# A change to a kernel

A Trainium2 kernel in raw Bass. Each change is traced through the code before it is run; then its result is given, and at the end why.

## The inputs

From the reference program:

~~~python
D_MODEL = 1024
BATCH = 1
SEQ = 512
DEPTH = 1
DEC_BATCH = 8
DEC_SEQ = 8
PAST_LEN = 4096
PAGE_SIZE = 128
N_BRANCH = 4
BR_WIDTH = D_MODEL // 2
SGU_GROUPS = 4
SGU_CHUNK = 128
SGU_GDIM = BR_WIDTH // SGU_GROUPS
LRU_HEADS = 4
LRU_HDIM = BR_WIDTH // LRU_HEADS
CONV_W = 4
LRU_C = 8.0
POOL_WINDOWS = (2, 4, 8, 16)
POOL_GROUPS = len(POOL_WINDOWS)
POOL_GDIM = BR_WIDTH // POOL_GROUPS
POOL_BUF = max(POOL_WINDOWS) - 1
HG_HEADS = 4
HG_DK = BR_WIDTH // HG_HEADS
HG_DV = BR_WIDTH // HG_HEADS
HG_CHUNK = 64
N_MEM = 256
X_HEADS = 4
X_HDIM = D_MODEL // X_HEADS
N_EXPERTS = 16
N_GROUPS = 4
EXPERTS_PER_GROUP = N_EXPERTS // N_GROUPS
TOP_K = 2
D_EXPERT = D_MODEL // 2
DN_ALPHA = (2 * DEPTH) ** 0.25
DN_BETA = (8 * DEPTH) ** -0.25
LN_EPS = 1e-5
RMS_EPS = 1e-6
SPLIT_POINTS = tuple(BR_WIDTH * k for k in range(1, 10))
IN_WIDTH = 9 * BR_WIDTH + N_BRANCH * D_MODEL
kernel_name = 'hybrid_gated_sgu_rglru_pool_hgrn2_moe_step'
~~~

The reference program's inputs, by name, type and shape:

~~~text
x_prompt: float32 [1, 512, 1024]
x_sample: float32 [8, 8, 1024]
mem_prompt: float32 [1, 256, 1024]
cache_mem_k: float32 [1, 8, 256, 4, 256]
cache_mem_v: float32 [1, 8, 256, 4, 256]
state_conv: float32 [1, 8, 3, 512]
state_rglru: float32 [1, 8, 512]
state_pool: float32 [1, 8, 15, 512]
state_hgrn: float32 [1, 8, 4, 128, 128]
ln_in_g: float32 [1024]
ln_in_b: float32 [1024]
w_in: float32 [1, 1024, 8704]
b_in: float32 [1, 8704]
sgu_ln_g: float32 [1, 512]
sgu_ln_b: float32 [1, 512]
sgu_w: float32 [1, 4, 128, 128]
sgu_b: float32 [1, 4, 128]
conv_w: float32 [1, 4, 512]
conv_b: float32 [1, 512]
lru_wr: float32 [1, 4, 128, 128]
lru_br: float32 [1, 512]
lru_wi: float32 [1, 4, 128, 128]
lru_bi: float32 [1, 512]
lru_lambda: float32 [1, 512]
pool_w: float32 [1, 4, 128, 128]
pool_b: float32 [1, 512]
pool_scale: float32 [1, 512]
hgrn_lb: float32 [1, 512]
hgrn_norm_g: float32 [1, 128]
w_branch: float32 [1, 4, 512, 1024]
w_out: float32 [1, 1024, 1024]
x_wq: float32 [1, 1024, 1024]
x_wk: float32 [1, 1024, 1024]
x_wv: float32 [1, 1024, 1024]
x_wo: float32 [1, 1024, 1024]
ln_g: float32 [1, 3, 1024]
ln_b: float32 [1, 3, 1024]
router_w: float32 [1024, 16]
router_b: float32 [16]
e_wg: float32 [1, 16, 1024, 512]
e_wu: float32 [1, 16, 1024, 512]
e_wd: float32 [1, 16, 512, 1024]
~~~

## The kernel

This version passes the check below. Parts that the changes do not touch are left out, as marked.

~~~python
from contextlib import ExitStack
import numpy as np
import concourse.bass as bass
from concourse import mybir
F32 = mybir.dt.float32
I32 = mybir.dt.int32
ALU = mybir.AluOpType
ACT = mybir.ActivationFunctionType
AX = mybir.AxisListType.X
D = 1024
W = 512
TP = 512
NSEQ, LSEQ = 8, 8
TS = NSEQ * LSEQ
T = TP + TS
P = 128
KD = D // P
KW = W // P
TILES = [P] * (TP // P) + [TS]
NT = len(TILES)
HALF = T // 2
PP = HALF * 2 - TP
PH = HALF - PP
NMEM, XH, XD = 256, 4, 256
NE, NG, EPG, DE = 16, 4, 4, 512
ALPHA = 2.0 ** 0.25
LN_EPS, RMS_EPS = 1e-5, 1e-6
CONV_W, POOL_BUF = 4, 15
# ... lines 29 to 36 left out
GU, GV, GY, GX, GC, GQ, GF, GI, GO, GZ = range(10)
# ... lines 38 to 41 left out
PAR_NG = PAR_PS + 4
PAR_N = PAR_NG + 1
C_ID, C_ONE, C_TRI, C_STRI, C_MASK = 0, 128, 256, 384, 512
# ... lines 45 to 48 left out
C_N = C_RC + 4 * 16
# ... lines 50 to 72 left out
def psum_schedule():
    uses, count = {}, [0] * 8
    def add(name, bank):
        uses[name] = (bank, count[bank])
        count[bank] += 1
    turn = {"low": 0, "high": 0}
    def low(name):
        add(name, turn["low"] % 4)
        turn["low"] += 1
# ... lines 82 to 94 stand in the diff
            merge_base = merge_base or list(count)
# ... lines 96 to 102 stand in the diff
    for t in range(NT):
        low(f"mix{t}a")
        low(f"mix{t}b")
        high(f"yT{t}a")
        high(f"yT{t}b")
# ... lines 108 to 135 left out
    return uses, merge_base, moe_base
def z_units():
    out = [("go", h) for h in range(KW)] + [(g, j) for j in range(KW) for g in ("xb", "c")]
    out += [(g, j) for j in range(KW) for g in ("yg", "u")] + [("v", t) for t in range(NT)]
    return out
def mixer_steps():
# ... lines 142 to 147 stand in the diff
    total = sum(weight.get(step[1], 1) for step in own)
    count, done = len(rest), 0
    for step in own:
        steps.append(step)
# ... lines 152 to 156 left out
        for _ in range(count):
# ... lines 158 to 183 left out
    for j in range(KW):
        steps.append(("sgu", "product", j))
        merge(1)
        steps.append(("sgu", "out", j))
# ... lines 188 to 194 stand in the diff
        what, h = step[1], step[2]
        if what == "keys":
            return [f"kdT{h}", f"kdS{h}"]
        if what == "state":
            return [f"U{h}", f"US{h}a", f"US{h}b"]
        if what == "diag":
            return [f"L{h}d", f"M{h}d"]
        if what.startswith("lev"):
            n = int(what[3:]) - 1
            if 0 <= n < len(LEVELS):
                return [f"L{h}{n}"] + ([f"M{h}{n}"] if LEVELS[n] <= 4 else [])
            return []
        if what == "out":
            return [f"OP{h}", f"OS{h}"]
        if what == "norm":
            return [f"SP{h}", f"SS{h}"]
        return []
    if step[0] == "states":
        return ["oc", "op", "oq"]
    if step[1] != "product":
# ... lines 215 to 227 stand in the diff
    plan += [(f"wq{c}", 1, f"q{c}3") for c in range(4)]
    plan += [(f"wx{c}", 1, f"att{NT - 1}{'ab'[c // 2]}") for c in range(4)]
    landed, out = [0] * RING, []
    for n, (name, dmas, last) in enumerate(plan):
# ... lines 232 to 236 left out
def trunk(nc, x_p, x_s, mem, ck, cv, st_conv, st_h, st_pool, st_hg, ln_in_g, ln_in_b, w_in, b_in, sgu_g, sgu_b_ln,
# ... lines 238 to 240 left out
    uses, merge_base, moe_base = psum_schedule()
    steps = mixer_steps()
    chunks, first_merge, landed_all = weight_plan()
# ... lines 244 to 248 left out
    with ExitStack() as ctx:
        base = 16512
        def place(name, at, shape, dtype=F32):
            size = int(np.prod(shape[1:]))
            assert base + 4 * (at + size) <= 229344, name
            return nc.alloc_sbuf_tensor_at(name, shape, dtype, offset=base + 4 * at, align_bytes=4)
        def sem(name):
            return ctx.enter_context(nc.semaphore(name))
        ring = place("ring", 0, [P, RING, SLOT])
        xT = place("xT", 12288, [P, KD, T])
# ... lines 259 to 264 left out
        lng = place("lng", 35840, [P, D])
        lnb = place("lnb", 36864, [P, D])
        s_old = place("s_old", 35840, [P, NSEQ, P])
        s_new = place("s_new", 36864, [P, NSEQ, P])
        cst = place("cst", 37888, [P, C_N])
        pc = place("pc", 40520, [P, 120])
# ... lines 271 to 273 left out
        swT = place("swT", 42176, [P, KW, P])
        sbT = place("sbT", 42688, [P, KW, TS])
        x_tok = place("x_tok", 42944, [P, NT, D])
# ... lines 277 to 282 left out
        xpad = place("xpad", 48704, [P, KW, 3 + TP + NSEQ * (3 + LSEQ)])
# ... lines 284 to 286 left out
        pst = place("pst", 52652, [P, KW, NSEQ * POOL_BUF])
        h0 = place("h0", 53132, [P, KW, NSEQ])
        mem_tok = place("mem_tok", 16896, [P, 2, D])
        memT = place("memT", 18944, [P, KD, NMEM])
        par = place("par", 20992, [P, P])
        raw_pool = place("raw_pool", 21120, [P, W])
        raw_conv = place("raw_conv", 21632, [P, W])
# ... lines 294 to 301 stand in the diff
        csum = place("csum", 42944 + 1422, [P, 2, POOL_BUF + TP + NSEQ * (POOL_BUF + LSEQ)])
        sgu_rows = place("sgu_rows", 51116, [P, W])
        sg_g = place("sg_g", 35840, [P, W])
        sg_b = place("sg_b", 36352, [P, W])
        gate = place("gate", 33280, [P, 2, HALF])
# ... lines 307 to 342 left out
        bank = [ctx.enter_context(nc.psum_tensor(f"bank{b}", [P, 512], F32)) for b in range(8)]
        full = [sem(f"bank{b}_full") for b in range(8)]
        free = [sem(f"bank{b}_free") for b in range(8)]
        passed = sem("loop_wait_passed")
        landed = [sem(f"ring{k}_landed") for k in range(RING)]
        def acquire(eng, name):
            b, n = uses[name]
            if n:
                eng.wait_ge(free[b], n)
            return bank[b], full[b]
        def loop_wait(eng, semaphore, value):
            eng.wait_ge(semaphore, value)
            eng.sem_inc(passed, 1)
        def plain_wait(eng, semaphore, value):
            eng.wait_ge(semaphore, value)
        def tiles_used(eng):
            eng.wait_ge(rt_eid, 1)
# ... lines 360 to 365 left out
        def arrived(eng, name):
            b, n = uses[name]
            eng.wait_ge(full[b], n + 1)
            return bank[b], free[b]
# ... lines 370 to 375 stand in the diff
        x0_stored, kv_stored, out_stored = sem("x0_stored"), sem("memory_kv_stored"), sem("outputs_stored")
        biased = sem("token_major_biased")
        hg_ln, hg_b, hg_e, hg_d, hg_k, hg_kd = (sem("hgrn_log"), sem("hgrn_cumulated"), sem("hgrn_decay"),
                                                sem("hgrn_tail_log"), sem("hgrn_tail"), sem("hgrn_keys"))
        hg_vm, hg_sub, hg_exp, hg_x, hg_att, hg_rs, hg_done = (
            sem("hgrn_values_masked"), sem("hgrn_level_log"), sem("hgrn_level_decay"), sem("hgrn_level_scaled"),
            sem("hgrn_scores"), sem("hgrn_rms"), sem("hgrn_head_done"))
        hg_snew, hg_stored = sem("hgrn_states_new"), sem("hgrn_states_stored")
        pl_pad, pl_d = sem("pool_padded"), sem("pool_differences")
        lr_c0, lr_y, lr_u, lr_l = sem("lru_abs"), sem("lru_exp"), sem("lru_one_plus"), sem("lru_ln")
        lr_xc, lr_a, lr_m, lr_s, lr_done = (sem("lru_conv"), sem("lru_decay"), sem("lru_square"), sem("lru_root"),
                                            sem("lru_head_done"))
        v_normed, st_cols, sgu_done = sem("spatial_values_normed"), sem("state_columns"), sem("sgu_done")
        mer_add = sem("merge_added")
        b_in_rows = b_in.rearrange("a (c p) -> (a c) p", p=P)
        win = w_in.rearrange("a (k p) n -> p (a k) n", p=P)
        def w1024(w, c):
            return w[0].rearrange("(k p) n -> p k n", p=P)[:, :, 256 * c:256 * c + 256]
        def slot_k8(k):
            return ring[:, k, :].rearrange("p (k n) -> p k n", k=KD)
# ... lines 396 to 399 left out
        table_rest = sem("table_past_tiles_zeroed")
        k_landed, v_landed = ([sem(f"memory_{x}{n}_landed") for n in range(2)] for x in ("keys", "values"))
        att_max, att_prob = sem("scores_max"), sem("probabilities")
        x2_stored, rt_landed, rt_logit, rt_chosen, rt_slots, rt_eid = (
            sem("x2_stored"), sem("router_inputs_landed"), sem("router_scores"), sem("experts_chosen"),
            sem("slots_written"), sem("tile_experts"))
        hot_ready, xg_idx, xg_landed = sem("slot_table_one_hots"), sem("gather_index"), [sem("rows0_gathered"), sem("rows1_gathered")]
        ys_stored, yab_landed = [sem("expert_rows0_stored"), sem("expert_rows1_stored")], [sem("pair0_gathered"), sem("pair1_gathered")]
        landed_hi = [sem(f"ring{k}_landed") for k in range(RING, 2 * RING)]
        mlanded = landed + landed_hi
        combined = sem("expert_rows_combined")
        rows_filled = sem("unused_tiles_filled")
        PAR_LOADS, RAW_LOADS, SMALL_LOADS = 9, 4 + NSEQ, 3
# ... lines 413 to 419 stand in the diff
                    if last is None:
                        i, k = divmod(n - RING - first_merge, 6)
                        u = MERGE_LAST[k]
                        b = 2 + u % 2
                        sp.wait_ge(full[b], merge_base[b] + 8 * i + u // 2 + 1)
                    else:
                        b, use = uses[last]
                        sp.wait_ge(full[b], use + 1)
            def load(n, parts):
# ... lines 429 to 462 stand in the diff
                if k % 3 == 0:
                    src = w_branch[0, bass.ds(br, 1), :, (k // 3) * 512:(k // 3) * 512 + 512]
                    return slot_k4(s), src.rearrange("a (k p) n -> p (a k) n", p=P)
                c = (k // 3) * 2 + k % 3 - 1
                return slot_k8(s), win[:, :, bass.ds(GZ * W + br * D + 256 * c, 256)]
# ... lines 468 to 471 left out
            with sp.Fori(PEEL + 1, 4) as i:
                for k in range(6):
                    u = MERGE_LAST[k]
                    b = 2 + u % 2
                    loop_wait(sp, full[b], i * 8 + (merge_base[b] - 8 + u // 2 + 1))
                    dst, src = merge_parts(3 - i, k)
                    sp.dma_start(dst, src).then_inc(landed[(first_merge + k) % RING], 16)
# ... lines 479 to 493 left out
            for u in range(2):
# ... lines 495 to 497 left out
                for k in range(6):
# ... lines 499 to 501 left out
                    dst, src = expert_parts(e, u, k)
                    sp.dma_start(dst, src).then_inc(mlanded[6 * u + k], 16)
            used = tiles_used(sp)
            with sp.Fori(1, MOE_T // 2) as i:
                for u in range(2):
                    with sp.If(i * 2 + u < used):
                        e = sp.value_load(eid[0:1, bass.ds(i * 2 + u, 1)], min_val=0, max_val=NE - 1)
                        for k in range(6):
                            b = chunk_bank[k]
                            loop_wait(sp, full[b], i * 2 + (moe_base[b] + u - 1))
                            dst, src = expert_parts(e, u, k)
                            sp.dma_start(dst, src).then_inc(mlanded[6 * u + k], 16)
        @block.scalar
        def _(act):
# ... lines 516 to 520 left out
            def copy_out(name, dst, cols, rows=P):
                ps, fr = arrived(act, name)
                act.activation(dst, ps[0:rows, cols[0]:cols[1]] if len(dst.shape) == 2 else
# ... lines 524 to 561 stand in the diff
                b = pc[:, col:col + 1]
                fn = {"yg": ACT.Gelu_apprx_tanh, "q": ACT.Silu, "go": ACT.Silu}.get(g, ACT.Identity)
                at = half * HALF
                if g == "xb":
                    if half == 0:
                        act.activation(xpad[:, j, 3:3 + HALF], ps[:, 0:HALF], fn, bias=b).then_inc(fr, 1)
                    else:
                        act.activation(xpad[:, j, 3 + HALF:3 + TP], ps[:, 0:PH], fn, bias=b)
# ... lines 570 to 578 stand in the diff
                        act.wait_ge(hg_done, h)
                    else:
                        act.wait_ge(x0_stored, 16 * NT)
                    f = f_all[:, h]
                    for half in range(2):
# ... lines 584 to 606 left out
                elif what == "norm":
                    for name, a, b in ((f"SP{h}", 0, TP), (f"SS{h}", TP, T)):
                        ps, fr = arrived(act, name)
                        act.activation(tmp[:, 4, a:b], ps[:, 0:b - a], ACT.Ln, bias=small[:, 32:33],
                                       scale=1.0 / P).then_inc(fr, 1)
# ... lines 612 to 620 stand in the diff
                    act.activation(tmp[:, 1], tmp[:, 1], ACT.Sqrt).then_inc(lr_s, 1)
                if what != "sigmoids":
                    return
# ... lines 624 to 630 left out
                for name, row, dst in ((f"rp{j}", PAR_BR, 1), (f"ip{j}", PAR_BI, 2)):
                    ps, fr = arrived(act, name)
                    act.activation(tmp[:, dst, 0:TP], ps[:, :], ACT.Sigmoid, bias=pc[:, row + j:row + j + 1]).then_inc(fr, 1)
                ps, fr = arrived(act, f"rs{j}")
                act.activation(tmp[:, 1, TP:T], ps[:, 0:TS], ACT.Sigmoid, bias=pc[:, PAR_BR + j:PAR_BR + j + 1])
                act.activation(tmp[:, 2, TP:T], ps[:, TS:2 * TS], ACT.Sigmoid,
                               bias=pc[:, PAR_BI + j:PAR_BI + j + 1]).then_inc(fr, 1)
# ... lines 638 to 641 left out
                act.activation(tmp[:, 1], tmp[:, 1], ACT.Tanh, scale=pc[:, 113 + j:114 + j]).then_inc(lr_a, 1)
            def merge_unit(wait, i, u):
                d = (u // 4) * 2 + (u % 4) // 2
                b = u % 2
                wait(act, full[b], i * 8 + (merge_base[b] + u // 2 + 1))
                wait(act, free[2 + b], i * 8 + (merge_base[2 + b] + u // 2))
# ... lines 648 to 656 stand in the diff
                    lru(step[1], step[2])
                elif step[0] == "merge":
                    if step == ("merge", 0, 0):
# ... lines 660 to 686 left out
            for item in range(ITEMS + 1):
# ... lines 688 to 692 left out
                if item < ITEMS:
                    rows, _, kset, _ = attention_item(item)
# ... lines 695 to 717 left out
            with act.Fori(0, MOE_T // 2) as i:
                for u in range(2):
                    with act.If(i * 2 + u < used):
# ... lines 721 to 725 left out
                        act.activation(hT[:, u], bank[4][:, :].rearrange("p (a b) -> p a b", a=4), ACT.Copy).then_inc(free[4], 1)
                        loop_wait(act, full[5], i * 2 + (moe_base[5] + u + 1))
                        loop_wait(act, ys_stored[u], i * 16 + 16)
                        act.activation(y_out[:, u, 0:512], bank[5][:, :], ACT.Copy).then_inc(free[5], 1)
                        loop_wait(act, free[5], i * 2 + (moe_base[5] + u + 1))
                        loop_wait(act, free[6], i * 2 + (moe_base[6] + u + 1))
# ... lines 732 to 737 left out
        def _(pe):
            ident = cst[:, C_ID:C_ID + P]
            def mm(out, lhsT, rhs, start, stop):
                return pe.matmul(out, lhsT, rhs, start=start, stop=stop)
            def released(name):
                b, n = uses[name]
                pe.wait_ge(free[b], n + 1)
            def arrived_chunk(name):
                slot, value = chunk[name]
# ... lines 747 to 752 stand in the diff
                for e in range(2):
                    for m2 in range(2):
                        c = 2 * k + e
                        m = pe.transpose(ps[:, 256 * e + P * m2:256 * e + P * m2 + P], mem_tok[:, m2, P * c:P * c + P], ident)
# ... lines 757 to 770 stand in the diff
            pe.transpose(ps[:, 0:PAR_N], par[0:PAR_N, :], ident[0:PAR_N, 0:PAR_N]).then_inc(fu, 1)
            pe.wait_ge(ld_raw, 16 * RAW_LOADS)
            ps, fu = acquire(pe, "pst")
            for j in range(KW):
                m = pe.transpose(ps[:, 120 * j:120 * j + 120], raw_pool[0:120, P * j:P * j + P], ident[0:120, 0:120])
# ... lines 776 to 782 left out
            ps, fu = acquire(pe, "sgw")
            for j in range(KW):
                m = pe.transpose(ps[:, P * j:P * j + P], raw_sw[:, j, :], ident)
            m.then_inc(fu, 1)
            ps, fu = acquire(pe, "wbd")
# ... lines 788 to 829 stand in the diff
                    pe.wait_ge(hg_kd, h + 1)
                    ps, fu = acquire(pe, f"kdT{h}")
                    for c in range(4):
                        m = pe.transpose(ps[:, P * c:P * c + P], tmp[:, 4, P * c:P * c + P], ident)
                    m.then_inc(fu, 1)
                    ps, fu = acquire(pe, f"kdS{h}")
                    pe.transpose(ps[0:TS, 0:P], tmp[:, 4, TP:T], ident).then_inc(fu, 1)
                elif what == "state":
# ... lines 838 to 845 left out
                    for s in range(2):
# ... lines 847 to 849 left out
                        mm(ps[:, :], kdT[0:TS, 4, :], rhs, True, True).then_inc(fu, 1)
# ... lines 851 to 887 left out
            def level(name, sname, left, right):
# ... lines 889 to 892 left out
                if sname:
                    ps, fu = acquire(pe, sname)
                    mm(ps[0:TS, 0:TS], left[:, TP:T], right[:, TP:T], True, True).then_inc(fu, 1)
            def both(weights, x, names):
                ps, fu = acquire(pe, names[0])
                mm(ps[:, :], weights, x[:, 0:TP], True, True).then_inc(fu, 1)
                ps, fu = acquire(pe, names[1])
                mm(ps[:, 0:TS], weights, x[:, TP:T], True, True).then_inc(fu, 1)
            def merge_unit(wait, i, u):
                d, half, gk, pk = (u // 4) * 2 + (u % 4) // 2, u % 2, (1, 2, 4, 5)[u // 4], (0, 3)[u // 8]
# ... lines 903 to 905 left out
                wait(pe, free[half], i * 8 + (merge_base[half] + u // 2))
                g_w = slot_k8((first_merge + gk) % RING)
                for k in range(KD):
                    m = mm(bank[half][:, 0:HALF], g_w[:, k, P * (d % 2):P * (d % 2) + P],
                           xT[:, k, half * HALF:half * HALF + HALF], k == 0, k == KD - 1)
                m.then_inc(full[half], 1)
                wait(pe, free[2 + half], i * 8 + (merge_base[2 + half] + u // 2))
                p_w = slot_k4((first_merge + pk) % RING)
                for k in range(KW):
# ... lines 915 to 923 stand in the diff
                    if step[2] == 0:
                        if step[1] == 0:
                            pe.wait_ge(hg_done, KW)
# ... lines 927 to 971 left out
            def token_major(name, x, w, t):
                rows = TILES[t]
                for s in range(2):
                    ps, fu = acquire(pe, f"{name}{t}{'ab'[s]}")
                    for c in range(2):
                        slot = arrived_chunk(f"{w}{2 * s + c}")
# ... lines 978 to 989 left out
            for c in range(4):
                slot = arrived_chunk(f"wq{c}")
# ... lines 992 to 1013 left out
            for item in range(ITEMS + 1):
                if item < ITEMS:
                    rows, at, kset, fresh = attention_item(item)
# ... lines 1017 to 1032 left out
                if item:
                    it = item - 1
                    rows, at, kset, fresh = attention_item(it)
# ... lines 1036 to 1039 left out
                    for s in range(2):
                        ps, fu = acquire(pe, f"PT{it}{'ab'[s]}")
                        for e in range(4):
                            h, m2 = 2 * s + e // 2, e % 2
# ... lines 1044 to 1133 left out
        def _(dve):
# ... lines 1135 to 1139 left out
            def released(name):
                b, n = uses[name]
                dve.wait_ge(free[b], n + 1)
# ... lines 1143 to 1162 left out
            def norm_tiles(get, g, b, done, before=None):
                first = n_ln[0]
                for t in range(NT + 1):
                    if t < NT:
                        if before:
                            before(t)
# ... lines 1169 to 1177 stand in the diff
                b, e1, x2, kk, e4, x5 = (tmp[:, n] for n in range(6))
                q, qe, f = q_all[:, h], f_all[:, h], f_all[:, h]
                bs = b[:, TP:T].rearrange("p (a c) -> p a c", c=LSEQ)
                bp = b[:, 0:TP].rearrange("p (a c) -> p a c", c=P)
                if what == "prep":
                    dve.wait_ge(hg_ln, h + 1)
                    link(dve.scalar_tensor_tensor(x2, f, 0.0, e4, ALU.min, ALU.subtract))
                    dve.tensor_tensor_scan(b, cst[:, C_RH:C_RH + T], x2, 0.0, ALU.mult, ALU.add).then_inc(hg_b, 1)
# ... lines 1186 to 1235 left out
                elif what.startswith("lev"):
                    n = int(what[3:])
                    if n < len(LEVELS):
                        step, size = LEVELS[n], (T if LEVELS[n] <= 4 else TP)
                        src = b[:, 0:size].rearrange("p (a u c) -> p a u c", u=2, c=step)
                        dst = (e1 if n % 2 == 0 else e4)[:, 0:size].rearrange("p (a u c) -> p a u c", u=2, c=step)
# ... lines 1242 to 1288 left out
            def pool(what, j):
# ... lines 1290 to 1299 left out
                src = c
                for n in range(j + 1):
                    h = 1 << n
                    lo = 2 * h - 1
                    dst = csum[:, n % 2, :]
                    link(dve.tensor_tensor(dst[:, lo:], src[:, lo:], src[:, lo - h:LP + NSEQ * LS - h], ALU.add))
                    src = dst
# ... lines 1307 to 1410 left out
            def merge_unit(wait, i, u, first=False, second=False):
                d, half = (u // 4) * 2 + (u % 4) // 2, u % 2
# ... lines 1413 to 1441 left out
            def freed(name, ins):
                b, n = uses[name]
                ins.then_inc(free[b], 1)
                dve.wait_ge(free[b], n + 1)
            def residual(name, t):
                rows = TILES[t]
                for s in range(2):
                    ps, _ = arrived(dve, f"{name}{t}{'ab'[s]}")
                    x = x_tok[0:rows, t, 512 * s:512 * s + 512]
# ... lines 1451 to 1457 stand in the diff
            for item in range(ITEMS + 1):
                if item < ITEMS:
                    rows = attention_item(item)[0]
                    m, p = smx[0:rows, item % 2, :], prob[item % 2][0:rows]
                    for s in range(2):
                        ps, _ = arrived(dve, f"S{item}{'ab'[s]}")
                        link(dve.tensor_reduce(m[:, 2 * s:2 * s + 2], ps[0:rows, :].rearrange("p (a c) -> p a c", a=2), AX, ALU.max))
                    dve.tensor_scalar(m[:, 0:4], m[:, 0:4], -XD ** -0.5, None, ALU.mult).then_inc(att_max, 1)
                if item:
                    r, at, _, _ = attention_item(item - 1)
# ... lines 1468 to 1472 left out
                if item < ITEMS:
# ... lines 1474 to 1476 left out
                    dve.tensor_tensor(p, p, m[:, 8:12].unsqueeze(2).to_broadcast([rows, XH, NMEM]), ALU.mult).then_inc(att_prob, 1)
# ... lines 1478 to 1512 left out
            link(dve.tensor_reduce(col["m2"], by(arr["scratch"], 4), AX, ALU.max))
# ... lines 1514 to 1542 left out
            slot = by(arr["slot"], NE)
# ... lines 1544 to 1550 left out
            link(dve.tensor_tensor(arr["slot"], arr["slot"], arr["chosen"], ALU.mult))
# ... lines 1552 to 1586 left out
            with dve.Fori(0, MOE_T // 2) as i:
                for u in range(2):
                    with dve.If(i * 2 + u < used):
# ... lines 1590 to 1593 left out
                        dve.tensor_copy(xgT[:, 1 - u, 4:8, :], bank[3][:, :].rearrange("p (a b) -> p a b", a=4)).then_inc(free[3], 1)
                        loop_wait(dve, full[6], i * 2 + (moe_base[6] + u + 1))
                        loop_wait(dve, ys_stored[u], i * 16 + 16)
                        dve.tensor_copy(y_out[:, u, 512:1024], bank[6][:, :]).then_inc(free[6], 1)
# ... lines 1598 to 1608 left out
            norm_tiles(tile_of, lng, lnb, ln_out, combine)
        @block.gpsimd
        def _(pool):
            def rows_of(ap):
# ... lines 1613 to 1621 stand in the diff
            pool.memset(small[:, 32:33], RMS_EPS).then_inc(zeroed, 1)
            pool.memset(small[:, 33:34], 1.0).then_inc(zeroed, 1)
            pool.memset(xpad[:, :, 0:3], 0.0).then_inc(zeroed, 1)
            at = 0
            for src in (b_in_rows, conv_w[0].rearrange("k (c p) -> (k c) p", p=P),
                        *(v.rearrange("a (c p) -> (a c) p", p=P) for v in (conv_b, lru_br, lru_bi, lru_lam, pool_b, pool_s)),
                        norm_g):
                pool.dma_start(par[at:at + src.shape[0], :], src).then_inc(ld_par, 16)
# ... lines 1630 to 1641 left out
            pool.dma_start(wp[:], pool_w[0].rearrange("h c d -> c h d")).then_inc(ld_small, 16)
            load_rows(bias_i[:], b_in[0, GI * W:GI * W + W], ld_bias)
            load_rows(bias_v[:], b_in[0, GV * W:GV * W + W], ld_bias)
# ... lines 1645 to 1655 stand in the diff
            def add_bias(buf, rows, name):
                pool.wait_ge(ld_bias, 32)
                for t in range(NT):
                    released(f"{name}{t}_0")
                    v = buf[0:TILES[t], t, :]
                    pool.tensor_tensor(v, v, rows[0:TILES[t]], ALU.add).then_inc(biased, 1)
            add_bias(i_tok, bias_i, "i")
            for h in range(KW):
# ... lines 1664 to 1666 left out
                else:
                    pool.wait_ge(ln_out, NT)
# ... lines 1669 to 1676 left out
            for j in range(KW):
# ... lines 1678 to 1688 left out
                pool.tensor_copy(cs[:, :, POOL_BUF:], ob[:, 2, j, TP:T].rearrange("p (b t) -> p b t", b=NSEQ)).then_inc(pl_pad, 1)
# ... lines 1690 to 1696 left out
            pool.dma_start(o_sgu[0].rearrange("b t c -> (b t) c"), v_tok[0:TS, 4, :]).then_inc(out_stored, 16)
# ... lines 1698 to 1702 left out
            for dst, src in outs:
                pool.dma_start(dst, src).then_inc(out_stored, 16)
            pool.wait_ge(sgu_done, KW)
            pool.wait_ge(v_normed, NT + 2)
            for t in range(NT):
# ... lines 1708 to 1719 stand in the diff
            def load_memory(n, values):
                item = loads[n]
                kset = attention_item(item)[2]
# ... lines 1723 to 1727 left out
                src = prompt[0, 0] if item == 0 else samples[0, item - 4]
                dst, landed_kv = ((kv_k, k_landed), (kv_v, v_landed))[values]
                pool.dma_start(dst[kset][:], src.rearrange("(m p) h d -> p m (h d)", p=P)).then_inc(landed_kv[kset], 16)
            load_memory(0, 0)
            for n in range(len(loads)):
# ... lines 1733 to 1735 left out
                if n == 1:
                    pool.wait_ge(ln_out, 2 * NT)
# ... lines 1738 to 1774 left out
            for t in range(NT):
                pool.wait_ge(ln_out, 3 * NT + t + 1)
                dst = y_p[0, P * t:P * t + P, :] if t < NT - 1 else y_s.rearrange("b t d -> (b t) d")
# ... lines 1778 to 1788 left out
def kernel(**inputs):
# ... lines 1790 to 1797 left out
    for name, a in named:
        arrays[f"in_{name}_dram"] = a
        args.append(nc.dram_tensor(f"in_{name}_dram", a.shape, _mybir.dt.from_np(a.dtype), kind="ExternalInput").ap())
    for i, shape in enumerate(_OUTS):
        args.append(nc.dram_tensor(f"out_{i}_dram", shape, _mybir.dt.float32, kind="ExternalOutput").ap())
# ... lines 1803 to 1805 left out
~~~

## The check

Each version is built for the chip and then run in the instruction-level simulator with its race detector on. The run must end, and the outputs must be finite and agree with the reference within bounds. A version can fail by a data race, a semaphore race, a deadlock, NaN or inf, wrong values, a read of memory that it has not written, or a refusal by the build. The simulator fills memory that was never written with NaN and refuses most reads of bytes that still belong to an earlier tile. The race detector takes semaphore waits and drains, with what follows from them, as order. Queue order serves between TensorE's matmuls and transposes, except in the row-tile case below; on another engine it does not order a compute instruction's write after an earlier compute instruction's read, whatever the distance. It also counts as data races, when nothing orders them, two engines on one PSUM bank and 32-partition quadrant, reads included; two matmuls from different row tiles of one tiling mode into one bank and quadrant; and two Pool instructions in which different Q7 cores both read or both write the same 16 partitions, the cores being counted from each operand's start partition. A wait on an engine's compute instruction covers its earlier compute instructions. Most reads of SBUF or PSUM bytes last written under another tensor's name are refused, padding included.

## Change 1, to the kernel above

~~~diff
--- before.py
+++ after.py
@@ -82,13 +82,11 @@
     def high(name):
         add(name, 4 + turn["high"] % 4)
         turn["high"] += 1
-    for name in [f"memT{k}" for k in range(4)] + ["par", "pst", "cst", "sgw", "wbd"]:
-        high(name)
-    for k in range(8):
-        low(f"kv{k}")
     for t in range(NT):
         high(f"xT{t}a")
         high(f"xT{t}b")
+    for name in [f"memT{k}" for k in range(4)] + ["par", "pst", "cst", "sgw", "wbd"]:
+        high(name)
     merge_base = None
     for step in mixer_steps():
         if step[0] == "merge":
@@ -96,7 +94,7 @@
             add(f"mg{step[1]}_{step[2]}", step[2] % 2)
             add(f"mp{step[1]}_{step[2]}", 2 + step[2] % 2)
         for name in step_units(step):
-            (low if step[0] == "z" else high)(name)
+            (low if step[0] in ("z", "kv") else high)(name)
     for b in range(4):
         count[b] += (4 - PEEL) * 8
     turn["low"] = 0
@@ -142,6 +140,8 @@
     steps = [("z", "i", t, 0) for t in range(NT)]
     steps += [("z", g, h, n) for h in range(KW) for g in ("q", "f") for n in range(2)]
     rest = [("z", g, j, n) for g, j in z_units() for n in range(1 if g == "v" else 2)]
+    for c in range(8):
+        rest.insert(4 * c + 2, ("kv", c))
     own = [("hgrn", what, h) for h in range(KW) for what in ["prep", "keys", "state", "diag"]
            + [f"lev{n}" for n in range(len(LEVELS) + 2)] + ["out", "norm"]]
     weight = {"prep": 5, "keys": 2, "out": 2, "norm": 3}
@@ -188,7 +188,15 @@
     merge(len(units))
     steps.append(("states",))
     return steps
+def step_chunks(step):
+    if step[0] == "kv":
+        return [f"w{'kv'[step[1] // 4]}{step[1] % 4}"]
+    g, j = step[1:3]
+    pair = {"q": "qf", "f": "qf", "xb": "xc", "c": "xc", "yg": "yu", "u": "yu"}
+    return [f"{g}0", f"{g}1"] if g in ("i", "v") else [f"go{j // 2}" if g == "go" else f"{pair[g]}{j}"]
 def step_units(step):
+    if step[0] == "kv":
+        return [f"kv{step[1]}"]
     if step[0] == "z":
         return [f"{step[1]}{step[2]}_{step[3]}"]
     if step[0] == "hgrn":
@@ -215,13 +223,14 @@
         return []
     return [f"{name}{step[2]}" for name in {"pool": ("pp", "ps"), "lru": ("rp", "ip", "rs"), "sgu": ("gp", "gs")}[step[0]]]
 def weight_plan():
-    plan = [(f"wk{c}", 1, f"kv{c}") for c in range(4)] + [(f"wv{c}", 1, f"kv{4 + c}") for c in range(4)]
-    plan += [(f"i{c}", 1, f"i{NT - 1}_0") for c in range(2)]
-    plan += [(f"qf{h}", 2, f"f{h}_1") for h in range(KW)]
-    plan += [(f"go{c}", 1, f"go{2 * c + 1}_1") for c in range(2)]
-    plan += [(f"xc{j}", 2, f"c{j}_1") for j in range(KW)]
-    plan += [(f"yu{j}", 2, f"u{j}_1") for j in range(KW)]
-    plan += [(f"v{c}", 1, f"v{NT - 1}_0") for c in range(2)]
+    first, last = [], {}
+    for step in mixer_steps():
+        if step[0] in ("z", "kv"):
+            for name in step_chunks(step):
+                if name not in last:
+                    first.append(name)
+                last[name] = step_units(step)[0]
+    plan = [(name, 2 if name[:2] in ("qf", "xc", "yu") else 1, last[name]) for name in first]
     before = len(plan)
     plan += [(f"merge{i}_{k}", 1, f"mp{i}_{MERGE_LAST[k]}" if i < PEEL else None) for i in range(4) for k in range(6)]
     plan += [(f"wo{c}", 1, f"mix{NT - 1}{'ab'[c // 2]}") for c in range(4)]
@@ -294,8 +303,7 @@
         raw_h = place("raw_h", 22144, [P, W])
         raw_sw = place("raw_sw", 22656, [P, KW, P])
         raw_sb = place("raw_sb", 23168, [P, KW, TS])
-        k_stage = place("k_stage", 30720, [P, 2, D])
-        v_stage = place("v_stage", 32768, [P, 2, D])
+        kv_stage = place("kv_stage", 16896, [P, 4, 2, NMEM])
         small = place("small", 53164, [P, 44])
         st_out = place("st_out", 30720, [P, 3, W])
         cpad = place("cpad", 42944, [P, 2, POOL_BUF + TP + NSEQ * (POOL_BUF + LSEQ)])
@@ -370,6 +378,7 @@
         ld_x, ld_rows, ld_cst, ld_par, ld_raw, ld_small, ld_bias = (
             sem("x_landed"), sem("norm_rows_landed"), sem("constants_landed"), sem("params_landed"),
             sem("raw_states_landed"), sem("mixer_weights_landed"), sem("bias_rows_landed"))
+        x_in = [sem(f"x{t}_landed") for t in range(NT)]
         zeroed, mem_landed, s0_landed = sem("zeroed"), sem("memory_landed"), sem("hgrn_state_landed")
         dve_step, act_step, pool_step = sem("vector_step"), sem("scalar_step"), sem("gpsimd_step")
         ln_var, ln_std, ln_out = sem("norm_variance"), sem("norm_deviation"), sem("norm_written")
@@ -413,7 +422,9 @@
         block = ctx.enter_context(nc.Block())
         @block.sync
         def _(sp):
-            sp.dma_start(mem_tok[:], mem[0].rearrange("(m p) n -> p m n", p=P)).then_inc(mem_landed, 16)
+            for t in range(NT):
+                src = x_p[0, P * t:P * t + P, :] if t < NT - 1 else x_s.rearrange("b t d -> (b t) d")
+                sp.dma_start(x_tok[0:TILES[t], t, :], src).then_inc(x_in[t], 16)
             def slot_free(n):
                 if n >= RING:
                     last = chunks[n - RING][3]
@@ -429,34 +440,22 @@
                 slot_free(n)
                 for dst, src in parts:
                     sp.dma_start(dst, src).then_inc(landed[chunks[n][1]], 16)
-            n = 0
-            for w in (x_wk, x_wv):
-                for c in range(4):
-                    load(n, [(slot_k8(chunks[n][1]), w1024(w, c))])
-                    n += 1
             def columns(g, at, size):
                 return win[:, :, g * W + at:g * W + at + size]
-            def pair(n, ga, gb, j):
-                s = slot_k8(chunks[n][1])
-                load(n, [(s[:, :, 0:P], columns(ga, j * P, P)), (s[:, :, P:2 * P], columns(gb, j * P, P))])
-            for c in range(2):
-                load(n, [(slot_k8(chunks[n][1]), columns(GI, 256 * c, 256))])
-                n += 1
-            for h in range(KW):
-                pair(n, GQ, GF, h)
-                n += 1
-            for c in range(2):
-                load(n, [(slot_k8(chunks[n][1]), columns(GO, 256 * c, 256))])
-                n += 1
-            for j in range(KW):
-                pair(n, GX, GC, j)
-                n += 1
-            for j in range(KW):
-                pair(n, GY, GU, j)
-                n += 1
-            for c in range(2):
-                load(n, [(slot_k8(chunks[n][1]), columns(GV, 256 * c, 256))])
-                n += 1
+            pairs = {"qf": (GQ, GF), "xc": (GX, GC), "yu": (GY, GU)}
+            for n in range(first_merge):
+                name, slot = chunks[n][0], slot_k8(chunks[n][1])
+                kind, c = name[:-1], int(name[-1])
+                if kind in pairs:
+                    ga, gb = pairs[kind]
+                    load(n, [(slot[:, :, 0:P], columns(ga, c * P, P)), (slot[:, :, P:2 * P], columns(gb, c * P, P))])
+                elif kind in ("wk", "wv"):
+                    load(n, [(slot, w1024(x_wk if kind == "wk" else x_wv, c))])
+                else:
+                    load(n, [(slot, columns({"i": GI, "go": GO, "v": GV}[kind], 256 * c, 256))])
+                if n == 1:
+                    sp.dma_start(mem_tok[:], mem[0].rearrange("(m p) n -> p m n", p=P)).then_inc(mem_landed, 16)
+            n = first_merge
             assert n == first_merge
             def merge_parts(br, k):
                 s = (first_merge + k) % RING
@@ -524,38 +523,17 @@
                                ps[0:rows, cols[0]:cols[1]].rearrange("p (a b) -> p a b", a=dst.shape[1]),
                                ACT.Copy).then_inc(fr, 1)
             act.dma_start(cst[:], cst_in).then_inc(ld_cst, 16)
-            for k in range(4):
-                copy_out(f"memT{k}", memT[:, 2 * k:2 * k + 2, :], (0, 512))
             def deviation(n, rows):
                 act.wait_ge(ln_var, n + 1)
                 o = 16 * (n % 2)
                 act.activation(small[0:rows, o + 15:o + 16], small[0:rows, o + 14:o + 15], ACT.Sqrt).then_inc(ln_std, 1)
-            for k in range(8):
-                if k < NT:
-                    deviation(k, TILES[k])
-                st = k_stage if k < 4 else v_stage
-                copy_out(f"kv{k}", st[:, :, 256 * (k % 4):256 * (k % 4) + 256], (0, 512))
             n_ln = NT
-            copy_out("par", pc[:, 0:PAR_N], (0, PAR_N))
-            copy_out("pst", pst[:], (0, 480))
-            ps, fr = arrived(act, "cst")
-            for j in range(KW):
-                dst = xpad[:, j, 3 + TP:].rearrange("p (b t) -> p b t", b=NSEQ)[:, :, 0:3]
-                act.activation(dst, ps[:, 24 * j:24 * j + 24].rearrange("p (b t) -> p b t", b=NSEQ), ACT.Copy)
-            act.activation(h0[:], ps[:, 96:128].rearrange("p (a b) -> p a b", a=KW), ACT.Copy).then_inc(fr, 1)
-            copy_out("sgw", swT[:], (0, 512))
-            copy_out("wbd", sbT[0:TS], (0, 256), TS)
-            for t in range(NT):
-                for s in range(2):
-                    copy_out(f"xT{t}{'ab'[s]}", xT[:, 4 * s:4 * s + 4, t * P:t * P + TILES[t]], (0, 4 * TILES[t]))
             def z_out(step):
                 _, g, j, half = step
                 name = step_units(step)[0]
                 ps, fr = arrived(act, name)
                 if g in ("i", "v"):
                     rows = TILES[j]
-                    if g == "i" and j == 0:
-                        act.wait_ge(kv_stored, 32)
                     act.activation((i_tok if g == "i" else v_tok)[0:rows, j, :], ps[0:rows, :], ACT.Copy).then_inc(fr, 1)
                     return
                 col = {"u": GU, "yg": GY, "xb": GX, "c": GC, "q": GQ, "f": GF, "go": GO}[g] * KW + j
@@ -570,9 +548,41 @@
                         dst = xpad[:, j, 3 + TP:].rearrange("p (b t) -> p b t", b=NSEQ)[:, :, 3:]
                         act.activation(dst, ps[:, PH:HALF].rearrange("p (b t) -> p b t", b=NSEQ), fn, bias=b).then_inc(fr, 1)
                     return
+                if (g, j, half) == ("u", 0, 0):
+                    act.wait_ge(kv_stored, 16 * 8)
                 dst = {"u": ob[:, 0, j], "yg": ob[:, 1, j], "c": ob[:, 2, j], "go": ob[:, 3, j],
                        "q": q_all[:, j], "f": f_all[:, j]}[g]
                 act.activation(dst[:, at:at + HALF], ps[:, 0:HALF], fn, bias=b).then_inc(fr, 1)
+            def released(eng, name):
+                b, n = uses[name]
+                eng.wait_ge(free[b], n + 1)
+            def kv_out(c):
+                if c >= 4:
+                    act.wait_ge(kv_stored, 16 * (c - 3))
+                copy_out(f"kv{c}", kv_stage[:, c % 4], (0, 512))
+                released(act, f"kv{c}")
+                out = (o_mk, o_mv)[c // 4][0, 0].rearrange("(m p) h d -> p m (h d)", p=P)
+                act.dma_start(out[:, :, 256 * (c % 4):256 * (c % 4) + 256], kv_stage[:, c % 4]).then_inc(kv_stored, 16)
+            for t in range(NT + 2):
+                if t < NT:
+                    deviation(t, TILES[t])
+                if 1 <= t <= NT:
+                    for s in range(2):
+                        copy_out(f"xT{t - 1}{'ab'[s]}", xT[:, 4 * s:4 * s + 4, (t - 1) * P:(t - 1) * P + TILES[t - 1]],
+                                 (0, 4 * TILES[t - 1]))
+                if t >= 2:
+                    z_out(("z", "i", t - 2, 0))
+            for k in range(4):
+                copy_out(f"memT{k}", memT[:, 2 * k:2 * k + 2, :], (0, 512))
+            copy_out("par", pc[:, 0:PAR_N], (0, PAR_N))
+            copy_out("pst", pst[:], (0, 480))
+            ps, fr = arrived(act, "cst")
+            for j in range(KW):
+                dst = xpad[:, j, 3 + TP:].rearrange("p (b t) -> p b t", b=NSEQ)[:, :, 0:3]
+                act.activation(dst, ps[:, 24 * j:24 * j + 24].rearrange("p (b t) -> p b t", b=NSEQ), ACT.Copy)
+            act.activation(h0[:], ps[:, 96:128].rearrange("p (a b) -> p a b", a=KW), ACT.Copy).then_inc(fr, 1)
+            copy_out("sgw", swT[:], (0, 512))
+            copy_out("wbd", sbT[0:TS], (0, 256), TS)
             def hgrn(what, h):
                 if what == "prep":
                     if h:
@@ -612,9 +622,6 @@
                     released(act, f"SP{h}")
                     released(act, f"SS{h}")
                     act.activation(tmp[:, 4], tmp[:, 4], ACT.Exp, scale=-0.5).then_inc(hg_rs, 1)
-            def released(eng, name):
-                b, n = uses[name]
-                eng.wait_ge(free[b], n + 1)
             def lru(what, j):
                 if what == "scan":
                     act.wait_ge(lr_m, j + 1)
@@ -648,9 +655,11 @@
                 col = i * (-8) + (PAR_BIN + GZ * KW + 8 * 3 + d)
                 act.activation(gate[:, b, :], bank[b][:, 0:HALF], ACT.Sigmoid,
                                bias=pc[:, bass.ds(col, 1)]).then_inc(free[b], 1)
-            for step in steps:
+            for step in steps[NT:]:
                 if step[0] == "z":
                     z_out(step)
+                elif step[0] == "kv":
+                    kv_out(step[1])
                 elif step[0] == "hgrn":
                     hgrn(step[1], step[2])
                 elif step[0] == "lru":
@@ -747,6 +756,49 @@
                 pe.wait_ge(landed[slot], value)
                 return slot
             pe.wait_ge(ld_cst, 16)
+            def turn_tokens(name, source, t, ready, value):
+                pe.wait_ge(ready, value)
+                rows = TILES[t]
+                for s in range(2):
+                    ps, fu = acquire(pe, f"{name}{t}{'ab'[s]}")
+                    for e in range(4):
+                        c = 4 * s + e
+                        m = pe.transpose(ps[:, rows * e:rows * e + rows], source[0:rows, t, P * c:P * c + P],
+                                         ident[0:rows, 0:rows])
+                    m.then_inc(fu, 1)
+            def z_mm(step):
+                _, g, j, half = step
+                ps, fu = acquire(pe, step_units(step)[0])
+                if g in ("i", "v"):
+                    rows = TILES[j]
+                    for c in range(2):
+                        slot = arrived_chunk(f"{g}{c}")
+                        for k in range(KD):
+                            m = mm(ps[0:rows, 256 * c:256 * c + 256], xT[:, k, P * j:P * j + rows],
+                                   slot_k8(slot)[:, k, :], k == 0, k == KD - 1)
+                    m.then_inc(fu, 1)
+                    return
+                slot = arrived_chunk(step_chunks(step)[0])
+                at = P * (j % 2) if g == "go" else {"q": 0, "f": P, "xb": 0, "c": P, "yg": 0, "u": P}[g]
+                for k in range(KD):
+                    m = mm(ps[:, 0:HALF], slot_k8(slot)[:, k, at:at + P], xT[:, k, half * HALF:half * HALF + HALF],
+                           k == 0, k == KD - 1)
+                m.then_inc(fu, 1)
+            def kv_mm(c):
+                slot = arrived_chunk(step_chunks(("kv", c))[0])
+                ps, fu = acquire(pe, f"kv{c}")
+                for m2 in range(2):
+                    for k in range(KD):
+                        m = mm(ps[:, 256 * m2:256 * m2 + 256], memT[:, k, P * m2:P * m2 + P], slot_k8(slot)[:, k, :],
+                               k == 0, k == KD - 1)
+                m.then_inc(fu, 1)
+            for t in range(NT + 1):
+                if t < NT:
+                    turn_tokens("xT", x_tok, t, ln_out, t + 1)
+                if t:
+                    released(f"xT{t - 1}a")
+                    released(f"xT{t - 1}b")
+                    z_mm(("z", "i", t - 1, 0))
             pe.wait_ge(mem_landed, 16)
             for k in range(4):
                 ps, fu = acquire(pe, f"memT{k}")
@@ -757,14 +809,6 @@
                 m.then_inc(fu, 1)
             for k in range(4):
                 released(f"memT{k}")
-            for c in range(8):
-                slot = arrived_chunk(f"w{'kv'[c // 4]}{c % 4}")
-                ps, fu = acquire(pe, f"kv{c}")
-                for m2 in range(2):
-                    for k in range(KD):
-                        m = mm(ps[:, 256 * m2:256 * m2 + 256], memT[:, k, P * m2:P * m2 + P], slot_k8(slot)[:, k, :],
-                               k == 0, k == KD - 1)
-                m.then_inc(fu, 1)
             pe.wait_ge(zeroed, 3)
             pe.wait_ge(ld_par, PAR_LOADS * 16)
             ps, fu = acquire(pe, "par")
@@ -788,42 +832,6 @@
             for j in range(KW):
                 m = pe.transpose(ps[0:TS, TS * j:TS * j + TS], raw_sb[0:TS, j, :], ident[0:TS, 0:TS])
             m.then_inc(fu, 1)
-            def turn_tokens(name, source, t, ready, value):
-                pe.wait_ge(ready, value)
-                rows = TILES[t]
-                for s in range(2):
-                    ps, fu = acquire(pe, f"{name}{t}{'ab'[s]}")
-                    for e in range(4):
-                        c = 4 * s + e
-                        m = pe.transpose(ps[:, rows * e:rows * e + rows], source[0:rows, t, P * c:P * c + P],
-                                         ident[0:rows, 0:rows])
-                    m.then_inc(fu, 1)
-            for t in range(NT):
-                turn_tokens("xT", x_tok, t, ln_out, t + 1)
-            for t in range(NT):
-                released(f"xT{t}a")
-                released(f"xT{t}b")
-            place_of = {"q": ("qf", 0), "f": ("qf", 1), "xb": ("xc", 0), "c": ("xc", 1), "yg": ("yu", 0), "u": ("yu", 1)}
-            def z_mm(step):
-                _, g, j, half = step
-                ps, fu = acquire(pe, step_units(step)[0])
-                if g in ("i", "v"):
-                    rows = TILES[j]
-                    for c in range(2):
-                        slot = arrived_chunk(f"{g}{c}")
-                        for k in range(KD):
-                            m = mm(ps[0:rows, 256 * c:256 * c + 256], xT[:, k, P * j:P * j + rows],
-                                   slot_k8(slot)[:, k, :], k == 0, k == KD - 1)
-                    m.then_inc(fu, 1)
-                    return
-                if g == "go":
-                    slot, at = arrived_chunk(f"go{j // 2}"), P * (j % 2)
-                else:
-                    slot, at = arrived_chunk(f"{place_of[g][0]}{j}"), P * place_of[g][1]
-                for k in range(KD):
-                    m = mm(ps[:, 0:HALF], slot_k8(slot)[:, k, at:at + P], xT[:, k, half * HALF:half * HALF + HALF],
-                           k == 0, k == KD - 1)
-                m.then_inc(fu, 1)
             def hgrn(what, h):
                 hc = slice(P * h, P * h + P)
                 if what == "keys":
@@ -915,9 +923,11 @@
                     rhs = ob[:, bass.ds(3 - i, 1), k, half * HALF:half * HALF + HALF].rearrange("p a n -> p (a n)")
                     m = mm(bank[2 + half][:, 0:HALF], p_w[:, k, P * (d % 4):P * (d % 4) + P], rhs, k == 0, k == KW - 1)
                 m.then_inc(full[2 + half], 1)
-            for step in steps:
+            for step in steps[NT:]:
                 if step[0] == "z":
                     z_mm(step)
+                elif step[0] == "kv":
+                    kv_mm(step[1])
                 elif step[0] == "hgrn":
                     hgrn(step[1], step[2])
                 elif step[0] == "merge":
@@ -1169,9 +1179,8 @@
                         norm_stats(get(t), TILES[t])
                     if t:
                         norm_apply(first + t - 1, get(t - 1), g, b, TILES[t - 1], done)
-            dve.wait_ge(ld_x, 16 * NT)
             dve.wait_ge(ld_rows, 32)
-            norm_tiles(lambda t: x_tok[0:TILES[t], t, :], lng, lnb, ln_out)
+            norm_tiles(lambda t: x_tok[0:TILES[t], t, :], lng, lnb, ln_out, lambda t: dve.wait_ge(x_in[t], 16))
             def cview(col, rows, shape):
                 return cst[0:rows, col:col + shape[1]].unsqueeze(1).to_broadcast([rows, shape[0], shape[1]])
             def hgrn(what, h):
@@ -1451,7 +1460,7 @@
                     freed(f"{name}{t}{'ab'[s]}", dve.scalar_tensor_tensor(x, x, ALPHA, ps[0:rows, :], ALU.mult, ALU.add))
             def tile_of(t):
                 return x_tok[0:TILES[t], t, :]
-            dve.wait_ge(ld_x, 32 * NT)
+            dve.wait_ge(ld_x, 16 * NT)
             dve.wait_ge(ld_rows, 112)
             dve.wait_ge(rows_filled, 16)
             norm_tiles(tile_of, lng, lnb, ln_out, lambda t: residual("mix", t))
@@ -1613,9 +1622,6 @@
                 return ap.unsqueeze(0).broadcast_to([P, ap.shape[0]])
             def load_rows(dst, src, s=None):
                 pool.dma_start(dst, rows_of(src)).then_inc(s or ld_rows, 16)
-            for t in range(4):
-                pool.dma_start(x_tok[:, t, :], x_p[0, P * t:P * t + P, :]).then_inc(ld_x, 16)
-            pool.dma_start(x_tok[0:TS, 4, :], x_s.rearrange("b t d -> (b t) d")).then_inc(ld_x, 16)
             load_rows(lng[:], ln_in_g)
             load_rows(lnb[:], ln_in_b)
             pool.memset(raw_sb[0:TS], 0.0).then_inc(zeroed, 1)
@@ -1645,11 +1651,6 @@
             for t in range(NT):
                 pool.wait_ge(ln_out, t + 1)
                 pool.dma_start(x0_d[P * t:P * t + TILES[t], :], x_tok[0:TILES[t], t, :]).then_inc(x0_stored, 16)
-            for (st, out, k) in ((k_stage, o_mk, 3), (v_stage, o_mv, 7)):
-                for c in range(k - 3, k + 1):
-                    b, n = uses[f"kv{c}"]
-                    pool.wait_ge(free[b], n + 1)
-                pool.dma_start(out[0, 0].rearrange("(m p) h d -> p m (h d)", p=P), st[:]).then_inc(kv_stored, 16)
             def released(name):
                 b, n = uses[name]
                 pool.wait_ge(free[b], n + 1)
@@ -1708,12 +1709,12 @@
                 pool.dma_start(x_tok[0:TILES[t], t, :], x0_d[P * t:P * t + TILES[t], :]).then_inc(ld_x, 16)
             load_rows(lng[:], ln_g[0, 0])
             load_rows(lnb[:], ln_b[0, 0])
-            pool.wait_ge(ld_x, 32 * NT)
+            pool.wait_ge(ld_x, 16 * NT)
             spare = MOE_T - MOE_MIN
             pool.dma_start(ys_d[MOE_MIN * P:].rearrange("(t p) n -> p t n", p=P),
                            x_tok[:, 0:1, :].to_broadcast([P, spare, D])).then_inc(rows_filled, 16)
             pool.dma_start(rw[:], rt_w.rearrange("(k p) e -> p k e", p=P)).then_inc(rt_landed, 16)
-            pool.wait_ge(kv_stored, 32)
+            pool.wait_ge(kv_stored, 16 * 8)
             pool.wait_ge(mer_add, 3 * 16)
             pool.wait_ge(out_stored, 16 * 7)
             loads = [0] + list(range(4, ITEMS))
~~~

### Trace

1. The hunks, in order.
- `psum_schedule`: the `xT` uses come before `memT`, `par`, `pst`, `cst`, `sgw`, `wbd` on banks 4-7. The `kv` uses join the low rotation (banks 0-3) inside the mixer steps.
- `mixer_steps`: eight `("kv", c)` steps go into `rest` at `4 * c + 2`. `step_chunks` is new and `step_units` gains `kv`.
- `weight_plan`: ring chunks are listed in order of first use.
- `k_stage` and `v_stage` give way to `kv_stage` at word 16896, shape `[P, 4, 2, 256]`.
- New semaphores `x_in[t]`. SP loads `x_tok` and issues the `mem_tok` load after chunk 1.
- Scalar: the prologue is reordered, the wait `kv_stored >= 32` at `i0` goes, a wait `kv_stored >= 128` stands at `u0`, and `kv_out` stores from the Scalar queue.
- PE: `turn_tokens` is interleaved with `z_mm` for `i`, and `kv_mm` becomes a step.
- Vector: a per-tile wait on `x_in[t]`, and `ld_x` drops to `16 * NT`.
- Pool: the `x_tok` loads and key/value stores go, `ld_x` waits for 80 and `kv_stored` for 128.

2. Banks. High rotation: `xT0a`..`xT4b` take banks 4,5,6,7,4,5,6,7,4,5. `memT0`..`memT3` take 6,7,4,5, then `par` 6, `pst` 7, `cst` 4, `sgw` 5, `wbd` 6. Both PE and Scalar visit these names in that order. Low rotation: `i0`..`i4` take 0,1,2,3,0, then the `q` and `f` units, then `rest` with `kv` inline. Both engines walk `steps[NT:]`, so the use counts match.

3. Prologue, deadlock question. PE order: T0, T1, z0, T2, z1, ..., T4, z3, z4. Scalar order: dev0; dev1, copy xT0; dev2, copy xT1, out i0; and so on to out i4 at t = 6. PE's T2 needs `free[4] >= 1`, given by copy `xT0a` at Scalar's t = 1. PE's z4 needs `free[0] >= 1`, given by out `i0` at t = 2. On Vector, `norm_tiles` runs stats(t) before apply(t-1). dev(t) therefore needs apply(t-2), which needs dev(t-2), already issued. No cycle forms. Each `z_mm` for tile t-1 reads only `xT` columns of that tile, behind `released(f"xT{t - 1}a")` and `b`. The `i` branch of `z_out` does not read `pc`, so its move ahead of `copy_out("par", ...)` is harmless.

4. Ring order. Chunks run `i0, i1, qf0..qf3, go0, wk0, go1, wk1, xc0, wk2, ...`. After the inserts, `kv c` sits at index 4c+2 of `rest`, so `kv7` sits at 30. The z units are 8 `go`, then 16 `xb`/`c`, then `yg0` twice and `u0`. With all eight `kv` steps ahead, z unit 26 (`u0`, half 0) lands at index 34, after `kv7`. The wait for 128 can be met. `ring` spans 12288 words; a chunk of 8 × 256 words gives six slots. In this order a chunk's last use comes before the first use of the chunk six places on, so `slot_free` cannot wait on a later use. The `mem_tok` load follows chunk 1, before any `slot_free` wait.

5. `ld_x` and `x_in`. The five first loads left `ld_x`, so the five reloads from `x0_d` alone give 80, which is `16 * NT` on Vector and Pool. Each `x_in[t]` has one DMA and a wait for its full 16.

6. `kv_stage` over `mem_tok`. Both cover words 16896..18943. The PE transposes read `mem_tok` and signal `full` for `memT k`, Scalar waits on those in `copy_out`, and later `arrived(act, "kv0")` waits on a matmul issued after all of them. The first write of `kv_stage` follows those reads. The store reads `kv_stage[:, c % 4]` after `released(act, f"kv{c}")`, which waits for the copy's completion. Shapes: source `[128, 2, 256]`, destination `[128, 2, 256]`, SBUF to DRAM on a hardware queue, no cast. `copy_out` rearranges with `a = 2`, which fits 512 columns.

7. Do other tensors share these words? The `u0` wait suggests that `ob[:, 0]` lies over `kv_stage` and perhaps `memT` (18944..20991). The placement of `ob`, `q_all`, `f_all` and `tmp` is in lines left out. If `ob` began at 16896 with 4 × 576 words a branch, `ob[:, 1]` would begin at 19200, inside `memT`. Its first write, `yg0`, comes at index 32, behind `arrived` on a matmul issued after `kv7`, so the `memT` reads would be covered. Writes to `ob[:, 2]` and `ob[:, 3]` now follow the `par`..`wbd` copies in Scalar's order. This cannot be settled further from the printed lines.

8. The wait inside `kv_out`. All eight stores increment one semaphore: `act.dma_start(...).then_inc(kv_stored, 16)`. The only waits on it in the loop are `if c >= 4: act.wait_ge(kv_stored, 16 * (c - 3))`. By hand:
- c = 0..3: no wait, four stores are issued, and the semaphore heads for 64.
- c = 4: wait for 16, then the copy overwrites slot 0, which store 0 reads.
- c = 5: wait for 32 with five stores issued, then slot 1.
- c = 7: wait for 64 with seven stores issued, then slot 3.

Does 16 at c = 4 mean store 0? Four stores have been issued with no wait between them, so any one of them, or parts of several, can supply those 16. The Trainium skill, "DMA: Bandwidth & Descriptors", states that completion is not first-in first-out per issuing engine. It also states that when two DMAs in flight share a semaphore, a later one's early completions can fill the count before the earlier one has finished.

9. Is there an order by another path? Store 0 is signalled only through `kv_stored`. `released(act, "kv1")` waits for the copy, not for the previous store. No engine waits on `kv_stored` before c = 4, so nothing puts store 0's increment ahead of those of stores 1, 2 and 3. Elapsed time between the steps is not order for the detector. The old code waited only for the total, 32 of two stores. The passing waits of the form `landed[slot] >= value` have `slot_free` between successive fills. The wait for 16 can be met by different increments. The overwrite of `kv_stage[:, 0]` is then unordered against store 0's read as a consequence, and the wait is met first.

10. Remaining places. The waits for `16 * 8` at `u0` and on Pool are totals of all eight stores and are sound. The removed wait at `i0` guarded the old stages at 30720..34815, which no longer exist. `i_tok` is now written earlier, and its placement is not printed. `released` for Scalar only moved up. Five more semaphores is small against 256 in hardware; the builder's limit is not printed.

11. Weighing. The prologue, bank counts, ring order and `ld_x` totals close. The unprinted overlaps in step 7 remain possible but have no support in the printed lines. The partial wait on `kv_stored` at c = 4 is structural and present on every schedule. It precedes the write-after-read on `kv_stage` slot 0 that depends on it. The forecast is a semaphore race at `act.wait_ge(kv_stored, 16 * (c - 3))`, with a data race on `kv_stage` as the second possibility.

Verdict before the run: it fails with a semaphore race (chance of passing: 10 in 100).

### Result

The version failed with a semaphore race.

~~~text
SemaphoreRace: Activation (I-684) waits for semaphore $145 memory_kv_stored >= 16, which can be met by Activation (I-592) (incremented it to 16) and also by Activation (I-667) (incremented it to 64): on hardware the wait may pass after either.
~~~

## Trying a fix

Step 8 found this fault: $145 `memory_kv_stored` >= 16 (I-684) is the c = 4 wait; I-592 reaching 16 and I-667 reaching 64 fit stores 0 and 3. Waiting for `16 * c` counts every store issued, including the slot's reader.

~~~diff
--- before.py
+++ after.py
@@ -559,5 +559,5 @@
             def kv_out(c):
                 if c >= 4:
-                    act.wait_ge(kv_stored, 16 * (c - 3))
+                    act.wait_ge(kv_stored, 16 * c)
                 copy_out(f"kv{c}", kv_stage[:, c % 4], (0, 512))
                 released(act, f"kv{c}")
~~~

At c = 4 to 7 exactly c stores have been issued, so 64, 80, 96 and 112 need all of them, and each next store is issued after its wait. Slot reuse then follows the earlier read. No semaphore or space is added, and no cycle arises because the stores wait on nothing later. A second fault in unprinted overlaps, such as `i_tok` or `ob`, remains the main risk. Chance of passing: 70 in 100.

The patched version passed the check.

The pass confirms that waiting for every store issued so far, `16 * c`, removes the race, and that no second fault that this check finds was hidden; the patched version was not run on a chip. It cures the fault with more order than needed: slot `c % 4` needs only store `c - 4`, but the wait also holds the copy until stores c - 3 to c - 1 finish, which gives up their overlap with it. A semaphore for each slot would avoid that.

## Why change 1 failed

A wait on a shared semaphore names a particular store only when every increment that it does not count is ordered after the wait, or after the increments that it counts. Here stores 1 to 3 are ordered after neither. That they can fill the count rests on the statement in the Trainium skill, "DMA: Bandwidth & Descriptors", on DMAs in flight that share a semaphore. The kernel before the change waited only for the total, 32 of two stores. On a chip the copy for c = 4 could overwrite `kv_stage[:, 0]` while store 0 still reads it, corrupting `o_mk` (not run).

The trace in hindsight. The forecast was right; steps 8 and 9 decided it. Step 4 gives the chunk order wrongly: `kv2` sits at index 10 of `rest` and the first `xb0` unit at index 11, so `wk2` comes before `xc0`. This slip did not touch the verdict. Step 7's layout of `ob` was a guess, and step 10 left the placement of `i_tok` and the semaphore limit open. The patched version keeps every placement, all the semaphores and the missing wait at `i0`, and it passed, so those doubts hid no fault that this check finds. The second possibility named, a data race on `kv_stage`, did not appear in the message; the stronger wait orders that overwrite as well.

To carry over. When DMAs share one semaphore, count those issued at each wait. A wait below their total names no single DMA unless the increments that it leaves out are ordered after the ones that it counts, whereas a wait for the total, or a semaphore per slot, does cover the DMA that matters.
